# A change to a kernel

A Trainium2 kernel in raw Bass. Each change is traced through the code before it is run; then its result is given, and at the end why.

## The inputs

From the reference program:

~~~python
D_MODEL = 1024
BATCH = 1
SEQ = 1024
DEPTH = 2
DEC_BATCH = 8
DEC_SEQ = 8
PAST_LEN = 8192
PAGE_SIZE = 128
N_EVEN = (DEPTH + 1) // 2
N_ODD = DEPTH // 2
HG_HEADS = 4
HG_KDIM = 128
HG_VDIM = D_MODEL // 2 // HG_HEADS
HG_QDIM = HG_HEADS * HG_KDIM
HG_WIDTH = HG_HEADS * HG_VDIM
MLA_HEADS = 4
QK_NOPE = 128
QK_ROPE = 64
V_HEAD = 128
Q_LORA = 384
KV_LORA = 256
LAT_DIM = KV_LORA + QK_ROPE
MLA_WIDTH = MLA_HEADS * V_HEAD
MLA_SCALE = (QK_NOPE + QK_ROPE) ** -0.5
ROPE_THETA = 10000.0
Q_BLOCK = 128
NEG_BIG = -1e30
TINY = 1e-30
GLA_HEADS = 4
GLA_KEY = D_MODEL // 2
GLA_VAL = D_MODEL
GLA_HK = GLA_KEY // GLA_HEADS
GLA_HV = GLA_VAL // GLA_HEADS
GATE_RANK = 16
GATE_TAU = 16.0
D_FF = 4 * D_MODEL
CHUNK = 64
EPS = 1e-6
EVEN_SPLIT = [HG_QDIM, HG_QDIM, HG_WIDTH, HG_WIDTH, Q_LORA, KV_LORA, QK_ROPE]
EVEN_COLS = sum(EVEN_SPLIT)
ODD_SPLIT = [GLA_KEY, GLA_KEY, GLA_VAL, GLA_VAL, GATE_RANK]
ODD_COLS = sum(ODD_SPLIT)
kernel_name = 'hybrid_hgrn2_mla_gla_decode_step'
~~~

The reference program's inputs, by name, type and shape:

~~~text
x_prompt: float32 [1, 1024, 1024]
x_sample: float32 [8, 8, 1024]
cache_mla: float32 [1, 640, 128, 320]
state_hgrn: float32 [1, 8, 4, 128, 128]
state_gla: float32 [1, 8, 4, 128, 256]
page_table: int32 [8, 64]
norm_mix: float32 [2, 1024]
norm_mlp: float32 [2, 1024]
norm_final: float32 [1024]
w_in_even: float32 [1, 1024, 2752]
lower_bounds: float32 [1, 512]
hgrn_norm: float32 [1, 128]
q_norm: float32 [1, 384]
w_uq: float32 [1, 384, 768]
kv_norm: float32 [1, 256]
w_uk: float32 [1, 4, 256, 128]
w_uv: float32 [1, 4, 256, 128]
w_out_even: float32 [1, 1024, 1024]
w_in_odd: float32 [1, 1024, 3088]
w_alpha2: float32 [1, 16, 512]
b_alpha: float32 [1, 512]
gla_norm: float32 [1, 256]
w_out_odd: float32 [1, 1024, 1024]
w_up: float32 [2, 1024, 4096]
w_down: float32 [2, 4096, 1024]
~~~

## The kernel

This version passes the check below. Parts that the changes do not touch are left out, as marked.

~~~python
import math
from contextlib import ExitStack
import numpy as np
import concourse.bass as bass
from concourse import mybir
F32 = mybir.dt.float32
F32R = mybir.dt.float32r
I32 = mybir.dt.int32
ACT = mybir.ActivationFunctionType
ALU = mybir.AluOpType
AX = mybir.AxisListType
P = 128
D = 1024
KD = D // P
SEQ = 1024
NB, TS = 8, 8
NS = NB * TS
T = SEQ + NS
HEADS = 4
# ... lines 20 to 24 left out
Q_LORA, KV_LORA, ROPE = 384, 256, 64
LAT = KV_LORA + ROPE
PAGES = 64
# ... lines 28 to 33 left out
LEVELS = [1, 2, 4, 8, 16, 32, 64]
Z_Q, Z_F, Z_I, Z_G, Z_CQ, Z_CKV, Z_KR = 0, 512, 1024, 1536, 2048, 2432, 2688
# ... lines 36 to 49 left out
    def sb(self, name, shape, dt=F32):
        return self.stack.enter_context(self.nc.sbuf_tensor(f"{self.name}_{name}", shape, dt))
# ... lines 52 to 55 left out
    def ps(self, name, shape, dt=F32):
        return self.stack.enter_context(self.nc.psum_tensor(f"{self.name}_{name}", shape, dt))
    def sem(self, name):
        self.sems.append(self.nc.alloc_semaphore(f"{self.name}_{name}"))
        return self.sems[-1]
# ... lines 61 to 196 left out
    def __init__(self, s, K, sq, own=None):
        self.K, self.sq, self.own = K, sq, own
# ... lines 199 to 229 left out
        self.K, self.sq = K, sq
# ... lines 231 to 283 left out
    for step in range(KD + LAG):
# ... lines 285 to 303 left out
def mlp_stage(nc, K, name, norm, w_up, w_down, following):
    PAIRS, HALF = FF // (2 * P), T // 2
    C = HALF // 2
    N = len(PRODUCTS)
    at = {p: n for n, p in enumerate(PRODUCTS)}
    BLOCKS, GROUPS = PAIRS // 2, KD // 2
    UNITS = BLOCKS * GROUPS
# ... lines 311 to 317 left out
    STEPS_UP = len(UP)
    DOWN = [(v, p) for v in range(UNITS) for p in PRODUCTS]
    STEPS = STEPS_UP + len(DOWN)
# ... lines 321 to 327 left out
    with Stage(nc, name) as s:
# ... lines 329 to 331 left out
        sums = s.sb("sums", [P, 2, 4 * P])
# ... lines 333 to 388 left out
        def slot(i):
            if i < STEPS_UP:
                return slot_of_cut(cut(i))
            k = (i - STEPS_UP) % SLOTS_DOWN
            return [w[:, k // 2, (k % 2) * 2 * P:(k % 2 + 1) * 2 * P].rearrange("p (k n) -> p k n", n=P) for w in (w_hi, w_lo)]
# ... lines 394 to 426 left out
        FIRST_FORMS = {1: (0, 0), 2: (1, 0), 3: (1, 1), B12: (0, 1)}
# ... lines 428 to 687 left out
        def _(dve):
# ... lines 689 to 692 left out
            def x_low(p):
                n = place[p]
                for kt in range(4):
                    dve.wait_ge(xhi_done, 4 * HIGHS.index(p) + kt + 1)
                    if p in FIRST_FORMS:
                        odd, half = FIRST_FORMS[p]
# ... lines 699 to 714 left out
            def form(p, kt):
# ... lines 716 to 842 left out
        def _(pe):
# ... lines 844 to 917 left out
            for v, p in DOWN:
# ... lines 919 to 921 left out
                of, q = {1: (v - 2, 4), 2: (v - 1, 2), 6: (v, 1), 5: (v - 1, 3), 7: (v, 6), 3: (v, 5), 4: (v, 7)}[p]
# ... lines 923 to 937 left out
def even_stage(nc, K, M, following):
    GROUPS = [("q", i) for i in range(HEADS)] + [("cq", i) for i in range(3)] + [("ckv", i) for i in range(2)] + [("kr", 0)]
# ... lines 940 to 942 left out
    at = {name: g for g, name in enumerate(GROUPS)}
# ... lines 944 to 949 left out
    with Stage(nc, "even") as s:
# ... lines 951 to 953 left out
        bank = [[s.ps(f"bank{i}{c}", [P, 512]) for c in range(NC)] for i in range(2)]
# ... lines 955 to 960 left out
        sums = [K.xT[:, 6, :], K.xT[:, 7, :]]
# ... lines 962 to 967 left out
        M.z_stored = [16 * len(STORED[i::2]) for i in range(2)]
# ... lines 969 to 974 left out
        LATENTS = dict(q=(0, 3, Q_LORA, norm_q), kv=(3, 2, KV_LORA, norm_kv))
# ... lines 976 to 1014 left out
        def _(act):
# ... lines 1016 to 1024 left out
            def squares(n, name):
                slot, count, _, _ = LATENTS[name]
# ... lines 1027 to 1066 left out
        def _(dve):
# ... lines 1068 to 1099 left out
            def normalise(n, name):
                slot, count, _, weight = LATENTS[name]
# ... lines 1102 to 1162 left out
def latent_stage(nc, K, M):
# ... lines 1164 to 1177 left out
    at = {name: n for n, (name, _) in enumerate(USES)}
# ... lines 1179 to 1183 left out
    with Stage(nc, "latent") as s:
# ... lines 1185 to 1191 left out
        filled, read_act, read_dve = s.sem("filled"), s.sem("read_act"), s.sem("read_dve")
# ... lines 1193 to 1196 left out
        hq, logf, hk, sig = (K.xT[:, i, :] for i in (M.HQ, M.LOGF, M.HK, M.SIG))
        block = s.block()
        x_rot = [M.qpe[:, 0, :], M.qpe[:, 1, :], M.kpe]
        def bank_of(name):
            return ring[at[name] % RB]
# ... lines 1202 to 1223 left out
        def _(pe):
# ... lines 1225 to 1247 left out
            for n in range(8):
                h, side = n // 2, n % 2
# ... lines 1250 to 1382 left out
def prompt_attention_stage(nc, K, M):
# ... lines 1384 to 1391 left out
    with Stage(nc, "pattn") as s:
# ... lines 1393 to 1397 left out
        S = [s.ps(f"S{i}", [P, SEQ]) for i in range(2)]
# ... lines 1399 to 1401 left out
        scored, masked, topped, ntopped = s.sem("scored"), s.sem("masked"), s.sem("topped"), s.sem("ntopped")
# ... lines 1403 to 1406 left out
        pages, unit = s.sb("pages", [P, NB * PAGES], I32), s.sb("unit", [P, 1])
        table_in, index_made, starts_in, q_silu, clamped = (s.sem(n) for n in (
# ... lines 1409 to 1423 left out
        def _(pool):
            parts = M.index.shape[1] * P // pages.shape[1] // 8
            pool.wait_ge(table_in, 32)
            for n in range(parts):
                of = slice(32 * n, 32 * n + 32)
# ... lines 1429 to 1434 left out
            hq = K.xT[:, M.HQ, :]
# ... lines 1436 to 1441 left out
        def _(dve):
# ... lines 1443 to 1465 left out
            def running_sum():
                logf = K.xT[:, M.LOGF, :]
# ... lines 1468 to 1514 left out
        def _(pe):
            def score(n):
# ... lines 1517 to 1526 left out
                for c, (k0, kn) in enumerate(chunks):
                    side = own if not wide(n) else c
                    of = slice(ROPE * side, ROPE * side + ROPE)
# ... lines 1530 to 1534 left out
                last.then_inc(scored, 1)
# ... lines 1536 to 1564 left out
            keep_running(pe, K, S[0], 5)
def even_mix_stage(nc, K, M):
    Q = HEADS * TS
    GR, BL = 4, 4
    STEPS = NB * PAGES // (GR * BL)
    PER = STEPS // NB
# ... lines 1571 to 1578 stand in the diff
    C = SEQ // P
    L, LS, UC = len(LEVELS) + 1, 4, 4
    SLOTS = 2 * STEPS // HEADS
    LEAD = 4
# ... lines 1583 to 1585 left out
    def banks_in_order():
        uses = [(("k", 0, u), "D" if u in DVE_UNITS else "A") for u in range(UNITS)]
# ... lines 1588 to 1602 left out
        for step in range(STEPS):
# ... lines 1604 to 1611 left out
    at = {name: n for n, (name, _) in enumerate(USES)}
# ... lines 1613 to 1616 left out
            copies[reader] += 1
            copied_at[name] = copies[reader]
    def sigmoids_at(step):
# ... lines 1620 to 1628 stand in the diff
        nm_new = s.sb("nm_new", [Q, NB])
        newmask = p[0:Q, :].rearrange("q (b t) -> q b t", b=NB)
        sn = pT[0:Q, :, :].rearrange("q n t -> q (n t)").rearrange("q (b t) -> q b t", b=NB)
        hq, logf, hk, hb, soft, q_dec = (K.xT[:, i, :] for i in (M.HQ, M.LOGF, M.HK, M.HB, 4, 5))
        x = [K.xT[:, 6, :], K.xT[:, 7, :]]
        gate_sig, ho = x
        dec = s.sb("dec", [P, 2, T])
        sq, rstd = dec[:, 0, :], dec[:, 1, :]
        vg = s.sb("vg", [P, T])
        k_tok, v_tok = s.sb("k_tok", [P, C + 1, P]), s.sb("v_tok", [P, C + 1, P])
# ... lines 1639 to 1644 stand in the diff
        KB = [s.ps(f"KB{i}", [P, 512]) for i in range(KT)]
# ... lines 1646 to 1652 stand in the diff
        scored, gm_made, topped, expd, rescaled = (s.sem(n) for n in ("scored", "gm_made", "topped", "expd", "rescaled"))
        valued, gathered = s.sem("valued"), s.sem("gathered")
        sn_made, sn_masked, sn_topped, nm_made, pn_made = (s.sem(n) for n in (
            "sn_made", "sn_masked", "sn_topped", "nm_made", "pn_made"))
        h_const, h_norm, f_in, q_in, v_in, gate_in, s0_in = (s.sem(n) for n in (
            "h_const", "h_norm", "f_in", "q_in", "v_in", "gate_in", "s0_in"))
        ho_stored, s0_stored, state_stored, row_back = (s.sem(n) for n in ("ho_stored", "s0_stored", "state_stored", "row_back"))
# ... lines 1660 to 1662 left out
        q_silu, q_ready, logged, clamped, b_made, k_diff, expb_out, k_decay = (s.sem(n) for n in (
            "q_silu", "q_ready", "logged", "clamped", "b_made", "k_diff", "expb_out", "k_decay"))
        q_dec_made, k_dec_made, diffed, decayed, x_made, paired, a_out = (s.sem(n) for n in (
            "q_dec_made", "k_dec_made", "diffed", "decayed", "x_made", "paired", "a_out"))
        s_made, h_valued, h_o_out, rstd_out, own_made, us_out = (s.sem(n) for n in (
            "s_made", "h_valued", "h_o_out", "rstd_out", "own_made", "us_out"))
        gate_made, normed, final, last_made = (s.sem(n) for n in ("gate_made", "normed", "final", "last_made"))
        s.take_over(M.o_stored)
        block = s.block()
        def row(base, h):
            return slice(base + h * P, base + (h + 1) * P)
        def half(ap, m, second):
            n = ap.shape[-1]
# ... lines 1676 to 1679 left out
        def ring_slot(i):
            return M.lat[:, i, :] if i < M.AHEAD else lat[:, i - M.AHEAD, :]
        def latents(step, j):
# ... lines 1683 to 1688 stand in the diff
            kind, h, n = name if len(name) == 3 else (*name, 0)
            if kind == "U":
                return s_made, C * h + UC * n + UC
            if kind == "S":
                return us_out, 2 * h + n + 1
# ... lines 1694 to 1734 stand in the diff
            sp.wait_ge(diffed, 7 * HEADS)
            sp.wait_ge(ho_stored, 16 * (HEADS - 1))
            for h in range(HEADS - 1):
                sp.dma_start(K.xT[:, h, :], K.mix[row(0, h), :]).then_inc(row_back, 16)
            for h, free in enumerate((None, None, (h_valued, 2 * HEADS), (gate_made, HEADS))):
                if free is not None:
                    sp.wait_ge(*free)
                sp.dma_start(K.xT[:, 3 + h, 0:SEQ], K.mix[row(4 * P, h), 0:SEQ]).then_inc(row_back, 16)
            store_s0(HEADS - 1)
            sp.wait_ge(state_stored, 16 * HEADS)
            sp.wait_ge(s0_stored, 16 * HEADS)
            sp.wait_ge(row_back, 16 * (2 * HEADS - 1))
        @block.gpsimd
        def _(pool):
            with nc.allow_non_contiguous_dma(reason="norm weights, once"):
                pool.dma_start(w_norm[:], K.hgrn_norm[0].rearrange("(c p) -> p c", p=P)).then_inc(h_norm, 16)
            def fetch(step):
                for j in range(GR):
                    g = step * GR + j
                    pool.indirect_dma_start(ring_slot(g % RING), None, cached_rows(K),
                                            bass.IndirectOffsetOnAxis(ap=index[:, g:g + 1], axis=0)).then_inc(lat_in[g % RING], 16)
            def prepare_q(h):
                pool.wait_ge(q_sig, h)
                pool.tensor_tensor(hq, hq, soft, ALU.mult).then_inc(q_silu, 1)
                pool.wait_ge(q_silu, h)
                pool.tensor_scalar(hq, hq, P ** -0.5, None, ALU.mult).then_inc(q_ready, 1)
            def difference(h, n):
                if n == 0:
                    if h:
                        pool.wait_ge(b_made, h)
                        pool.wait_ge(*filled(("m", h - 1, NC - 1)))
                if n == 1 and h:
                    pool.wait_ge(normed, h)
                if n >= 2:
                    pool.wait_ge(x_made, 7 * h + n - 1)
# ... lines 1770 to 1774 left out
            def own_values(h):
                pool.wait_ge(*emptied(("v", h, 2)))
                if h:
                    pool.wait_ge(*filled(("S", h - 1, 1)))
                pool.tensor_tensor(v_own[:], v_tok[0:NS, C:C + 1, :].broadcast_to([NS, NB, P]),
                                   own[:].unsqueeze(2).broadcast_to([NS, NB, P]), ALU.mult).then_inc(own_made, 1)
            def gate_silu(h):
                pool.wait_ge(gate_sigged, h + 1)
                pool.tensor_tensor(vg[:], vg[:], gate_sig, ALU.mult).then_inc(gate_made, 1)
            def slot(n):
                for h in range(HEADS):
                    own_slot = n + LEAD - SLOTS * h
                    if own_slot == -1 and h:
                        prepare_q(h)
                    if 4 <= own_slot <= 10:
                        difference(h, own_slot - 4)
                    if own_slot == 11:
                        own_values(h)
                    if own_slot == 14:
                        gate_silu(h)
# ... lines 1795 to 1802 left out
            for step in range(STEPS):
                slot(2 * step)
                if step and step + 2 < STEPS:
                    pool.wait_ge(valued, step)
                    fetch(step + 2)
                slot(2 * step + 1)
        @block.tensor
        def _(pe):
            def bank(name):
                if at[name] >= KT:
                    pe.wait_ge(*emptied(USES[at[name] - KT][0]))
# ... lines 1814 to 1841 stand in the diff
                pe.wait_ge(expd, step + 1)
                for n in range(BL):
                    end = pe.transpose(b[:, n * P:(n + 1) * P], p[:, n * P:(n + 1) * P], K.ident[:])
# ... lines 1845 to 1850 stand in the diff
                    if 2 * (step + 1) == SLOTS * h + 16 - LEAD:
                        pe.wait_ge(h_o_out, h + 1)
                    if h and 2 * (step + 1) == SLOTS * h + 4 - LEAD:
                        pe.wait_ge(a_out, L * h + 1)
                for r in range(BL):
                    for j in range(GR):
                        end = pe.matmul(O[j * Q:(j + 1) * Q, 0:KV_LORA], pT[:, place[r], j * Q:(j + 1) * Q],
                                        latents(step, j)[:, r * LAT:r * LAT + KV_LORA], start=(r == 0), stop=(r == BL - 1))
# ... lines 1859 to 1867 left out
            def level(h, li):
# ... lines 1869 to 1874 left out
                else:
                    pe.wait_ge(x_made, 7 * h + li)
                    pe.wait_ge(a_out, L * h + li)
# ... lines 1878 to 1886 left out
                end.then_inc(paired, 1)
# ... lines 1888 to 1924 left out
            def slot(n):
                for h in range(HEADS):
                    own_slot = n + LEAD - SLOTS * h
                    if own_slot == first_level_at(h):
                        level(h, 0)
                    if 7 <= own_slot <= 13:
                        level(h, own_slot - 6)
                    if own_slot == VALUES_AT:
                        pe.wait_ge(v_in, 16 * h + 16)
                        turn_tokens(h, "v", vg)
                    if own_slot == 9:
                        pe.wait_ge(k_dec_made, h + 1)
                        turn_tokens(h, "d", soft)
                    if own_slot == 11:
                        chunk_states(h, 0)
                    if own_slot == 13:
                        chunk_states(h, 1)
                    if own_slot == 15:
                        head_values(h)
                    if own_slot == 17:
                        head_end(h)
            for b in range(NB):
                for c, w in ((0, P), (1, P), (2, ROPE)):
                    k = M.ckv_new[:, c, :] if c < 2 else M.kpe_new[0:ROPE, :]
                    end = pe.matmul(S[0:Q, b * NS:(b + 1) * NS], M.qs[0:w, c, b, :, :].rearrange("p h t -> p (h t)"), k,
                                    start=(c == 0), stop=(c == 2))
# ... lines 1951 to 1957 stand in the diff
                score(step)
                slot(2 * step)
# ... lines 1960 to 1966 left out
                if later:
                    for u in range(2, UNITS):
                        turn_keys(step + 1, u)
                slot(2 * step + 1)
            turn_p(STEPS - 1)
            value(STEPS - 1)
        @block.scalar
        def _(act):
            def copy_keys(step, u):
# ... lines 1976 to 1982 stand in the diff
                    act.wait_ge(*filled(("p", step - 1)))
                sums = den if step % PER == 0 else gsum
                act.activation(p[:], S[:], ACT.Exp, bias=nm[:, step:step + 1], scale=SCALE,
# ... lines 1986 to 1989 left out
            def copy_p(step):
                act.wait_ge(*filled(("p", step)))
# ... lines 1992 to 1995 left out
                act.activation(pT[:].rearrange("p n q -> p (n q)"), bank_of(("p", step))[:], ACT.Copy).then_inc(read_act, 1)
            def sigmoids(h):
                if h:
                    act.wait_ge(f_in, 16 * h)
                if h:
                    act.wait_ge(x_made, 7 * h)
                    act.wait_ge(k_dec_made, h)
                    act.wait_ge(paired, L * (h - 1) + 1)
                    act.wait_ge(*filled(("d", h - 1, 2)))
                act.activation(hk, logf, ACT.Sigmoid, scale=-1.0).then_inc(k_sig, 1)
                if h:
                    act.wait_ge(q_in, 16 * h)
                act.activation(soft, hq, ACT.Sigmoid).then_inc(q_sig, 1)
                act.wait_ge(k_sig, h)
                act.activation(logf, logf, ACT.Sigmoid).then_inc(f_sig, 1)
            def gate_sigmoid(h):
                act.wait_ge(gate_in, 16 * h + 16)
                act.wait_ge(paired, L * h + L)
                act.activation(gate_sig, vg[:], ACT.Sigmoid).then_inc(gate_sigged, 1)
            def log_gate(h):
                act.wait_ge(f_clamped, h)
                act.activation(logf, logf, ACT.Ln).then_inc(logged, 1)
            def decay_forms(h):
                if h:
                    act.wait_ge(b_made, h)
# ... lines 2021 to 2064 left out
            def slot(n):
                for h in range(HEADS):
                    own_slot = n + LEAD - SLOTS * h
                    if own_slot == 16:
                        head_out(h)
                    if own_slot == 14:
                        gate_sigmoid(h)
                    if own_slot == 1 and h:
                        log_gate(h)
                    if own_slot == 4:
                        decay_forms(h)
                    if own_slot == 5:
                        key_decay(h)
                    if own_slot == VALUES_AT:
                        copy_values(h)
                    if own_slot == 9:
                        copy_decayed_keys(h)
                    if 5 <= own_slot <= 11:
                        decays(h, own_slot - 5)
                for h in range(HEADS):
                    own_slot = n + LEAD - SLOTS * h
                    if own_slot == 17:
                        mean_logs(h)
                    if own_slot == 18:
                        root(h)
            def shift(form, to, chunk, frm):
                act.activation(q[to:to + ROPE, form, :, :],
                               M.qs[frm:frm + ROPE, chunk, :, :, :].rearrange("p b h t -> p b (h t)"), ACT.Copy).then_inc(q_made, 1)
            def after_copies(n):
                for h in range(1, HEADS):
                    if n + LEAD - SLOTS * h == -2:
                        sigmoids(h)
            shift(2, 0, 2, 0)
            shift(3, ROPE, 0, 0)
            shift(4, 0, 0, ROPE)
# ... lines 2100 to 2105 stand in the diff
                slot(n)
            for b in range(NB):
                act.wait_ge(nm_made, 1)
                act.activation(pn[:, b, :], sn[:, b, :], ACT.Exp, bias=nm_new[:, b:b + 1], scale=SCALE,
                               accum_out=den_new[:, b:b + 1]).then_inc(pn_made, 1)
            for n in range(-LEAD, 0):
                slot(n)
            for step in range(STEPS):
                later = step + 1 < STEPS
# ... lines 2115 to 2125 left out
                if later:
                    for u in ACT_UNITS[1 + len(early):]:
                        copy_keys(step + 1, u)
                slot(2 * step + 1)
            copy_p(STEPS - 1)
        @block.vector
        def _(dve):
            def copy_keys(step, u):
# ... lines 2134 to 2140 stand in the diff
                out = m if step % PER == 0 else gm
                dve.tensor_reduce(out[:, col], S[:], AX.X, ALU.max).then_inc(gm_made, 1)
                dve.wait_ge(gm_made, step + 1)
                if step % PER == 0:
                    dve.tensor_scalar(nm[:, col], m[:, col], -SCALE, None, ALU.mult).then_inc(topped, 1)
                else:
                    dve.tensor_tensor(m[:, col], m[:, before], gm[:, col], ALU.max)
                    dve.tensor_scalar(nm[:, col], gm[:, col], m[:, before], -SCALE, ALU.max, ALU.mult).then_inc(topped, 1)
            def gather(step):
                col, before = slice(step, step + 1), slice(step - 1, step)
# ... lines 2151 to 2161 left out
            def mix_gate(h):
                dve.wait_ge(f_sig, h)
                dve.tensor_scalar(logf, logf, lb[:, 4, h:h + 1], lb[:, 3, h:h + 1], ALU.mult, ALU.add).then_inc(f_mixed, 1)
                dve.wait_ge(f_mixed, h)
                dve.tensor_scalar(logf, logf, TINY, None, ALU.max).then_inc(f_clamped, 1)
                dve.wait_ge(k_sig, h)
                dve.tensor_scalar(hk, hk, lb[:, 4, h:h + 1], None, ALU.mult).then_inc(k_ready, 1)
            def running_sum(h, between):
                dve.wait_ge(logged, h)
                dve.tensor_scalar(logf, logf, 0.0, None, ALU.min).then_inc(clamped, 1)
# ... lines 2172 to 2175 left out
                dve.tensor_tensor_scan(hb, starts[:], logf, 0.0, ALU.mult, ALU.add).then_inc(b_made, 1)
# ... lines 2177 to 2263 left out
            def apply_gate(h):
                dve.wait_ge(gate_made, h + 1)
                dve.wait_ge(normed, h + 1)
                dve.tensor_tensor(ho, ho, vg[:], ALU.mult).then_inc(final, 1)
            def has_running_sum(n):
                return any(n + LEAD - SLOTS * h == 3 for h in range(1, HEADS))
            def slot(n, last_keys=None):
                for h in range(HEADS):
                    own_slot = n + LEAD - SLOTS * h
                    if own_slot == -1 and h:
                        mix_gate(h)
                    if own_slot == 3 and h:
                        running_sum(h, last_keys)
                    if own_slot == 4:
                        to_chunk_end(h)
                    if own_slot == 5:
                        decayed_queries(h)
                    if own_slot == 6:
                        decayed_keys(h)
                    if own_slot == (4 if h else 7):
                        keep(h, 0)
                    if 8 <= own_slot <= 14:
                        keep(h, own_slot - 7)
                    if 6 <= own_slot <= 12:
                        scale(h, own_slot - 6)
                    if own_slot == 18:
                        normalise(h)
                for h in range(HEADS):
                    if n + LEAD - SLOTS * h == 19:
                        apply_gate(h)
            def bank_slot(n):
                for h in range(HEADS):
                    own_slot = n + LEAD - SLOTS * h
                    if own_slot == 11:
                        states(h, 0)
                    if own_slot == 13:
                        states(h, 1)
# ... lines 2301 to 2307 stand in the diff
                dve.wait_ge(fold_made, n - 1)
                dve.tensor_tensor(fold[:], fold[:], K.ident[:, n * Q:(n + 1) * Q], ALU.add).then_inc(fold_made, 1)
            for u in DVE_UNITS:
                copy_keys(0, u)
            dve.wait_ge(mask_in, 16)
            dve.wait_ge(sn_made, 1)
            dve.tensor_tensor(sn, S[0:Q, :].rearrange("p (b t) -> p b t", b=NB), newmask, ALU.add).then_inc(sn_masked, 1)
# ... lines 2315 to 2340 left out
def odd_stage(nc, K, G, following):
    GROUPS = [("R", 0), ("R", 1), ("A", 0), ("R", 2), ("R", 3), ("R", 4)]
# ... lines 2343 to 2347 left out
    at = {name: g for g, name in enumerate(GROUPS)}
# ... lines 2349 to 2352 left out
    FORMS = len(LEVELS) + 2
    K_DEC, Q_DEC = len(LEVELS), len(LEVELS) + 1
    LS = 4
# ... lines 2356 to 2373 left out
    with Stage(nc, "odd") as s:
# ... lines 2375 to 2377 left out
        bank = [[s.ps(f"bank{i}{c}", [P, 512]) for c in range(NC)] for i in range(2)]
# ... lines 2379 to 2394 left out
        gate_in, starts_in, logit_made, biased = (s.sem(n) for n in ("gate_in", "starts_in", "logit_made", "biased"))
        abs_out, sig_out, soft_out, log_sig, clamped, b_made = (s.sem(n) for n in (
# ... lines 2397 to 2407 left out
        def form(h, n):
# ... lines 2409 to 2522 left out
        def _(dve):
# ... lines 2524 to 2564 left out
            def scale(h, n):
# ... lines 2566 to 2572 left out
                if n == Q_DEC:
                    C = SEQ // P
# ... lines 2575 to 2671 left out
def gla_stage(nc, K, G):
    VC = 2
    V = VC * P
    C = SEQ // P
    L, LS = len(LEVELS) + 1, 4
    ITEMS, FB, RB = L + 1, G.FB, 5
    K_DEC, Q_DEC = len(LEVELS), len(LEVELS) + 1
    UC = 512 // V
    SLOTS = L
# ... lines 2681 to 2711 left out
    at = {name: n for n, (name, _) in enumerate(USES)}
# ... lines 2713 to 2717 left out
    with Stage(nc, "gla") as s:
# ... lines 2719 to 2724 left out
        state, s0 = s.sb("state", [P, C, V]), s.sb("s0", [P, 2, NB, V])
# ... lines 2726 to 2728 left out
        HB, PB = s.ps("HB", [P, C, P]), s.ps("PB", [P, 512])
        ring = [s.ps(f"R{i}", [P, 512]) for i in range(RB)]
        pair = [PB[0:NS, 0:NS], PB[0:NS, NS:2 * NS]]
        f_in = [s.sem(f"f_in{i}") for i in range(FB)]
        norm_in, cleared, own4_made = s.sem("norm_in"), s.sem("cleared"), s.sem("own4_made")
        k_in, v_in, q_in, gate_in, s0_in = (s.sem(n) for n in ("k_in", "v_in", "q_in", "gate_in", "s0_in"))
        filled, read_act, read_dve = s.sem("filled"), s.sem("read_act"), s.sem("read_dve")
        paired, a_out, s_made, o_read, o_summed, own_made, us_made = (s.sem(n) for n in (
            "paired", "a_out", "s_made", "o_read", "o_summed", "own_made", "us_made"))
        rstd_out, gate_made, normed, final = (s.sem(n) for n in ("rstd_out", "gate_made", "normed", "final"))
        state_stored = s.sem("state_stored")
        s0_stored, last_gate_in = [s.sem(f"s0_stored{i}") for i in range(2)], s.sem("last_gate_in")
# ... lines 2741 to 2745 left out
        def bank_of(name):
            return ring[at[name] % RB]
# ... lines 2748 to 2824 left out
        def _(pool):
# ... lines 2826 to 2845 left out
            def store_state(h):
                pool.wait_ge(s_made, C * h + C)
                pool.dma_start(K.gla_prompt[h, :, :], state[:, C - 1, :]).then_inc(state_stored, 16)
            def store_s0(h):
                pool.wait_ge(us_made, 4 * h + 4)
                pool.dma_start(K.gla_sample[:, h, :, :].rearrange("b k v -> k b v"), s0[:, h % 2, :, :]).then_inc(s0_stored[h % 2], 16)
# ... lines 2852 to 2866 left out
        def _(pe):
# ... lines 2868 to 2915 left out
            def values(h, part):
                vc, side = part // 2, part % 2
# ... lines 2918 to 2920 left out
                for n in range(4):
                    c = 4 * side + n
                    out, of = b[:, n * P:(n + 1) * P], slice(vc * P, (vc + 1) * P)
# ... lines 2924 to 2928 left out
            def sample_values(h):
# ... lines 2930 to 2933 left out
                for vc in range(VC):
                    out, of = b[:, vc * NS:(vc + 1) * NS], slice(vc * P, (vc + 1) * P)
# ... lines 2936 to 2973 left out
        def _(act):
            def value_out(h, part):
                vc, side = part // 2, part % 2
# ... lines 2977 to 3129 left out
def even_out_stage(nc, K, M, following):
    N, GR = KD, 4
    Q = HEADS * TS
# ... lines 3133 to 3146 left out
        bank = [[s.ps(f"bank{i}{c}", [P, 512]) for c in range(NC)] for i in range(2)]
# ... lines 3148 to 3359 left out
def odd_out_stage(nc, K, G, following):
    N, VC, LAST = KD, 2, 6
    V = VC * P
    with Stage(nc, "oddout") as s:
# ... lines 3364 to 3366 left out
        bank = [[s.ps(f"bank{i}{c}", [P, 512]) for c in range(NC)] for i in range(2)]
# ... lines 3368 to 3373 left out
        o_summed, mean_made, logged, rstd_out, normed, final = (s.sem(n) for n in (
# ... lines 3375 to 3517 left out
        M = Kit()
        def keep(on, name, shape, dt=F32):
            return on.enter_context(nc.sbuf_tensor(f"mla_{name}", shape, dt))
        M.wuv, M.rows_new = keep(stack, "wuv", [P, 2, HEADS, P]), keep(stack, "rows_new", [NS, LAT])
        M.ckv_new, M.kpe_new = keep(stack, "ckv_new", [P, 2, NS]), keep(stack, "kpe_new", [P, NS])
        M.qs = keep(stack, "qs", [P, 3, NB, HEADS, TS])
        M.AHEAD = 4
        M.HQ, M.LOGF, M.HK, M.HB, M.SIG = 0, 1, 2, 3, 6
        M.lb = keep(stack, "lb", [P, 5, HEADS])
        M.lat, M.index = keep(stack, "lat", [P, M.AHEAD, 4 * LAT]), keep(stack, "index", [P, NB * PAGES // 4], I32)
# ... lines 3528 to 3538 left out
        Q, M.PER = HEADS * TS, PAGES // 16
        M.fold, M.acc = keep(stack, "fold", [P, Q]), keep(stack, "acc", [P, NB, KV_LORA])
        M.m, M.den = keep(stack, "m", [P, NB * M.PER]), keep(stack, "den", [P, NB * M.PER])
        M.pn, M.m_new, M.den_new = keep(stack, "pn", [Q, NB, NS]), keep(stack, "m_new", [Q, NB]), keep(stack, "den_new", [Q, NB])
        even_mix_stage(nc, K, M)
        even_out_stage(nc, K, M, following)
def second_mixer(nc, K, between, following):
    with ExitStack() as stack:
        G = Kit()
        def keep(name, shape, dt=F32):
# ... lines 3549 to 3552 left out
        L = len(LEVELS) + 1
# ... lines 3554 to 3561 left out
        def keep(name, shape, dt=F32):
            return stack.enter_context(nc.sbuf_tensor(name, shape, dt))
        K.xT = keep("xT", [P, KD, T])
        K.ident, K.ones = keep("ident", [P, P]), keep("ones", [P, P])
        K.norms, K.eps = keep("norms", [P, 4, KD]), keep("eps", [P, 1])
        K.first, K.acc = keep("first", [P, KD * P]), keep("acc", [P, T])
# ... lines 3568 to 3577 left out
def constants():
    f = np.float32
    pos = np.concatenate([np.arange(SEQ)] + [PAGES * P + np.arange(TS)] * NB)
    inv = (ROPE_THETA ** (-np.arange(ROPE // 2) / (ROPE // 2))).astype(f)
    ang = (pos.astype(f)[None, :] * inv[:, None]).astype(np.float64)
    cos = np.tile(np.cos(ang), (4, 1)).astype(f)
    sin = np.tile(np.concatenate([-np.sin(ang), np.sin(ang)]), (2, 1)).astype(f)
    rot = np.zeros((P, P), f)
    rot[np.arange(P) ^ (ROPE // 2), np.arange(P)] = 1
    i = np.arange(P)
    s, t = i[:, None], i[None, :]
    causal = np.where(t <= s, 0, NEG).astype(f)
    tok, row = np.arange(NS), np.arange(HEADS * TS)
    seen = ((tok[None, None, :] // TS == np.arange(NB)[None, :, None])
            & (tok[None, None, :] % TS <= (row % TS)[:, None, None]))
    pairs = [s == t] + [(s // (2 * m) == t // (2 * m)) & (s % (2 * m) < m) & (t % (2 * m) >= m) for m in LEVELS]
    starts = np.ones((P, T), f)
    starts[:, 0:SEQ:P] = 0
    starts[:, SEQ::TS] = 0
    return dict(c_ident=np.eye(P, dtype=f), c_cos=cos, c_sin=sin, c_rot=rot, c_causal=causal,
# ... lines 3598 to 3603 stand in the diff
               gla_state_sample=(1, NB, HEADS, P, 2 * P))
def bind(nc, a, o):
# ... lines 3606 to 3611 stand in the diff
    K.w_up, K.w_down, K.w_uq, K.w_uk, K.w_uv = a["w_up"], a["w_down"], a["w_uq"], a["w_uk"], a["w_uv"]
    K.q_norm, K.kv_norm, K.hgrn_norm, K.gla_norm = a["q_norm"], a["kv_norm"], a["hgrn_norm"], a["gla_norm"]
    K.lower_bounds, K.w_alpha2, K.b_alpha = a["lower_bounds"], a["w_alpha2"], a["b_alpha"]
    K.c_ident, K.c_cos, K.c_sin, K.c_rot, K.c_causal = a["c_ident"], a["c_cos"], a["c_sin"], a["c_rot"], a["c_causal"]
    K.c_newmask, K.c_levels, K.c_starts, K.c_own = a["c_newmask"], a["c_levels"], a["c_starts"], a["c_own"]
    K.c_unit = a["c_unit"]
    K.z = nc.dram_tensor("projections", [Z_ROWS, T], F32, kind="Internal").ap()
    K.mix = nc.dram_tensor("mixed", [D, T], F32, kind="Internal").ap()
    K.forms = nc.dram_tensor("forms", [HEADS, len(LEVELS) + 2, P, T], F32, kind="Internal").ap()
    K.hidden = nc.dram_tensor("hidden", [len(PRODUCTS), FF // (2 * P), P, T // 2], F32, kind="Internal").ap()
    K.x_save = nc.dram_tensor("residual", [P, KD, T], F32, kind="Internal").ap()
    K.y_prompt, K.y_sample = o["y_prompt"][0], o["y_sample"].rearrange("b t d -> (b t) d")
    K.rows_prompt = o["mla_rows_prompt"][0, 0]
    K.rows_sample = o["mla_rows_sample"][0].rearrange("b t c -> (b t) c")
    K.hgrn_prompt, K.hgrn_sample = o["hgrn_state_prompt"][0, 0], o["hgrn_state_sample"][0]
    K.gla_prompt, K.gla_sample = o["gla_state_prompt"][0, 0], o["gla_state_sample"][0]
    return K
def kernel(**inputs):
# ... lines 3630 to 3636 stand in the diff
    program(nc, bind(nc, a, o))
    result = run_bass_kernel_spmd(nc, [arrays], core_ids=[0]).results[0]
    return tuple(result[f"out_{n}"] for n in OUTPUTS)
~~~

## The check

Each version is built for the chip and then run in the instruction-level simulator with its race detector on. The run must end, and the outputs must be finite and agree with the reference within bounds. A version can fail by a data race, a semaphore race, a deadlock, NaN or inf, wrong values, a read of memory that it has not written, or a refusal by the build. The simulator fills memory that was never written with NaN and refuses most reads of bytes that still belong to an earlier tile.

## Change 1, to the kernel above

~~~diff
--- before.py
+++ after.py
@@ -1571,8 +1571,10 @@
     GROUPS = STEPS * GR
     RING = 12
     KT = 4
-    UNITS = 10
-    ACT_UNITS, DVE_UNITS = (0, 2, 4, 5, 7, 8, 9), (1, 3, 6)
+    COME = (3,)
+    NCOME = len(COME)
+    UNITS = 8
+    ACT_UNITS, DVE_UNITS = (0, 2, 4, 5, 7), (1, 3, 6)
     FORMS = (0, 1, 2, 2, 3, 4)
     ROWF = BL * LAT
     place = [(n % 2) * 2 + n // 2 for n in range(BL)]
@@ -1620,9 +1622,10 @@
         return any(2 * step + LEAD - SLOTS * h == 14 for h in range(HEADS))
     with Stage(nc, "mix") as s:
         lat = s.sb("lat", [P, RING - M.AHEAD, ROWF])
-        keys = s.sb("keys", [P, UNITS, 512])
+        keys = s.sb("keys", [P, 3 * 5 * 256])
+        kd = s.sb("kd", [P, 2, 4 * NCOME, LAT])
         index = M.index
-        q = s.sb("q", [P, 6, NB, Q])
+        q = s.sb("q", [P, 7, NB, Q])
         fold, acc, m, den, pn, m_new, den_new = M.fold, M.acc, M.m, M.den, M.pn, M.m_new, M.den_new
         p, pT = s.sb("p", [P, 512]), s.sb("pT", [P, BL, P])
         gm, nm, alpha, gsum = (s.sb(n, [P, STEPS]) for n in ("gm", "nm", "alpha", "gsum"))
@@ -1639,6 +1642,7 @@
         a = s.sb("a", [P, C + 1, P])
         state, s0 = s.sb("state", [P, C, P]), s.sb("s0", [P, NB, P])
         v_own = s.sb("v_own", [NS, NB, P])
+        pages = nc.alloc_sbuf_tensor_at("mix_pages", [P, NB * P], I32, offset=nc.sbuf_base - 4 * NB * P)[NS:NS + 1, 0:NB * PAGES]
         levels, starts, own = s.sb("levels", [P, L, P], I32), s.sb("starts", [P, T]), s.sb("own", [NS, NB])
         last_dec = s.sb("last_dec", [P, C + NB])
         w_norm, lb = s.sb("w_norm", [P, 1]), M.lb
@@ -1646,7 +1650,8 @@
         S, O, HB = s.ps("S", [P, 512]), s.ps("O", [P, 512]), s.ps("HB", [P, C, P])
         pair = [O[0:NS, 256:256 + NS], O[0:NS, 256 + NS:256 + 2 * NS]]
         o_sample = O[:, 256 + 2 * NS:256 + 3 * NS]
-        mask_in = s.sem("mask_in")
+        mask_in, table_in = s.sem("mask_in"), s.sem("table_in")
+        kd_in = [s.sem(f"kd_in{i}") for i in range(2)]
         lat_in = [s.sem(f"lat_in{i}") for i in range(RING)]
         q_made, fold_made = s.sem("q_made"), s.sem("fold_made")
         turned, read_act, read_dve = s.sem("turned"), s.sem("read_act"), s.sem("read_dve")
@@ -1683,6 +1688,12 @@
             return ring_slot((step * GR + j) % RING)
         def bank_of(name):
             return KB[at[name] % KT]
+        def unit_width(u):
+            return 512 if u < 7 else 256
+        def wait_rows(pe, step, j):
+            g = step * GR + j
+            if g >= M.AHEAD:
+                pe.wait_ge(lat_in[g % RING], 16 * (g // RING + (g % RING >= M.AHEAD)))
         def filled(name):
             return turned, at[name] + 1
         def emptied(name):
@@ -1694,41 +1705,77 @@
             return (read_dve if kind == "k" and n in DVE_UNITS else read_act), copied_at[name]
         @block.sync
         def _(sp):
+            def fetch_keys(step):
+                if step >= 2:
+                    sp.wait_ge(scored, step - 1)
+                for n in range(NCOME):
+                    for i in range(4):
+                        c = step * 16 + 4 * COME[n] + i
+                        page = sp.value_load(pages[0:1, c:c + 1], min_val=0, max_val=K.cache_turned.shape[0] - 1)
+                        sp.dma_start(kd[:, step % 2, 4 * n + i, :],
+                                     K.cache_turned[bass.ds(page, 1), :, :].rearrange("a p c -> p (a c)")).then_inc(kd_in[step % 2], 16)
+            def store_s0(h):
+                sp.wait_ge(us_out, 2 * h + 2)
+                sp.dma_start(K.hgrn_sample[:, h, :, :].rearrange("b k v -> k b v"), s0[:]).then_inc(s0_stored, 16)
+            def store_o(h):
+                sp.wait_ge(final, h + 1)
+                sp.dma_start(K.mix[row(0, h), :], ho).then_inc(ho_stored, 16)
+            def next_state(h):
+                store_s0(h - 1)
+                sp.wait_ge(s0_stored, 16 * h)
+                sp.dma_start(s0[:], K.state_hgrn[0][:, h, :, :].rearrange("b k v -> k b v")).then_inc(s0_in, 16)
+            def next_gate(h):
+                if h:
+                    sp.wait_ge(b_made, h)
+                sp.dma_start(logf, K.z[row(Z_F, h + 1), :]).then_inc(f_in, 16)
+            def next_value(h):
+                store_o(h - 1)
+                sp.dma_start(vg[:], K.z[row(Z_I, h), :]).then_inc(v_in, 16)
+            def output_gate(h):
+                sp.wait_ge(*filled(("v", h, 2)))
+                sp.dma_start(vg[:], K.z[row(Z_G, h), :]).then_inc(gate_in, 16)
+            def next_query(h):
+                sp.wait_ge(x_made, 7 * h + 7)
+                sp.wait_ge(paired, L * h + 1)
+                sp.wait_ge(q_dec_made, h + 1)
+                sp.dma_start(hq, K.z[row(Z_Q, h + 1), :]).then_inc(q_in, 16)
+            def store_state(h):
+                sp.wait_ge(s_made, C * h + C)
+                sp.dma_start(K.hgrn_prompt[h, :, :], state[:, C - 1, :]).then_inc(state_stored, 16)
+            def slot(n):
+                for h in range(HEADS):
+                    own_slot = n + LEAD - SLOTS * h
+                    if own_slot == 1 and h:
+                        next_state(h)
+                    if own_slot == 2 and h + 1 < HEADS:
+                        next_gate(h)
+                    if own_slot == 2 and h:
+                        next_value(h)
+                    if own_slot == 5:
+                        output_gate(h)
+                    if own_slot == 12 and h + 1 < HEADS:
+                        next_query(h)
+                    if own_slot == 14:
+                        store_state(h)
+            sp.dma_start(pages, K.page_table).then_inc(table_in, 16)
             sp.dma_start(newmask, K.c_newmask).then_inc(mask_in, 16)
             sp.dma_start(starts[:], K.c_starts).then_inc(h_const, 16)
+            sp.wait_ge(table_in, 16)
+            fetch_keys(0)
             sp.dma_start(levels[:], K.c_levels).then_inc(h_const, 16)
             sp.dma_start(own[:], K.c_own).then_inc(h_const, 16)
             sp.dma_start(vg[:], K.z[row(Z_I, 0), :]).then_inc(v_in, 16)
             for i in range(2):
                 sp.wait_ge(M.o_stored[i], 16 * HEADS // 2)
             sp.dma_start(s0[:], K.state_hgrn[0][:, 0, :, :].rearrange("b k v -> k b v")).then_inc(s0_in, 16)
-            def store_s0(h):
-                sp.wait_ge(us_out, 2 * h + 2)
-                sp.dma_start(K.hgrn_sample[:, h, :, :].rearrange("b k v -> k b v"), s0[:]).then_inc(s0_stored, 16)
-            def store_o(h):
-                sp.wait_ge(final, h + 1)
-                sp.dma_start(K.mix[row(0, h), :], ho).then_inc(ho_stored, 16)
-            for h in range(HEADS):
-                if h:
-                    store_s0(h - 1)
-                    sp.wait_ge(s0_stored, 16 * h)
-                    sp.dma_start(s0[:], K.state_hgrn[0][:, h, :, :].rearrange("b k v -> k b v")).then_inc(s0_in, 16)
-                if h + 1 < HEADS:
-                    if h:
-                        sp.wait_ge(b_made, h)
-                    sp.dma_start(logf, K.z[row(Z_F, h + 1), :]).then_inc(f_in, 16)
-                if h:
-                    store_o(h - 1)
-                    sp.dma_start(vg[:], K.z[row(Z_I, h), :]).then_inc(v_in, 16)
-                sp.wait_ge(*filled(("v", h, 2)))
-                sp.dma_start(vg[:], K.z[row(Z_G, h), :]).then_inc(gate_in, 16)
-                if h + 1 < HEADS:
-                    sp.wait_ge(x_made, 7 * h + 7)
-                    sp.wait_ge(paired, L * h + 1)
-                    sp.wait_ge(q_dec_made, h + 1)
-                    sp.dma_start(hq, K.z[row(Z_Q, h + 1), :]).then_inc(q_in, 16)
-                sp.wait_ge(s_made, C * h + C)
-                sp.dma_start(K.hgrn_prompt[h, :, :], state[:, C - 1, :]).then_inc(state_stored, 16)
+            fetch_keys(1)
+            for n in range(-LEAD, 0):
+                slot(n)
+            for step in range(STEPS):
+                slot(2 * step)
+                if step + 2 < STEPS:
+                    fetch_keys(step + 2)
+                slot(2 * step + 1)
             sp.wait_ge(x_made, 7 * HEADS)
             sp.wait_ge(paired, L * HEADS)
             sp.wait_ge(*filled(("d", HEADS - 1, 2)))
@@ -1814,28 +1861,36 @@
                 return bank_of(name)
             def turn_keys(step, u):
                 b = bank(("k", step, u))
-                side, part_of = u // 5, u % 5
-                if part_of == 0:
-                    for j in (2 * side, 2 * side + 1):
-                        g = step * GR + j
-                        if g >= M.AHEAD:
-                            pe.wait_ge(lat_in[g % RING], 16 * (g // RING + (g % RING >= M.AHEAD)))
-                for i in range(4):
+                if u == 0:
+                    wait_rows(pe, step, 0)
+                    wait_rows(pe, step, 1)
+                if u == 5:
+                    wait_rows(pe, step, 2)
+                for i in range(unit_width(u) // P):
+                    j, part_of = (i // 2, u) if u < 5 else (2, 2 * (u - 5) + i // 2)
                     col = (i % 2) * 2 * LAT + part_of * P
-                    end = pe.transpose(b[:, i * P:(i + 1) * P], latents(step, 2 * side + i // 2)[:, col:col + P], K.ident[:])
+                    end = pe.transpose(b[:, i * P:(i + 1) * P], latents(step, j)[:, col:col + P], K.ident[:])
                 end.then_inc(turned, 1)
             def score(step):
                 b = step // PER
                 pe.wait_ge(*emptied(("k", step, ACT_UNITS[-1])))
                 pe.wait_ge(*emptied(("k", step, DVE_UNITS[-1])))
+                pe.wait_ge(kd_in[step % 2], 64 * NCOME * (step // 2 + 1))
                 if step:
                     pe.wait_ge(expd, step)
                 for f, part_of in enumerate(FORMS):
-                    odd = f // 3
+                    odd, c = f // 3, f % 3
                     for j in range(GR):
-                        end = pe.matmul(S[j * Q:(j + 1) * Q, odd * 256:(odd + 1) * 256], q[:, f, b, :],
-                                        keys[:, 5 * (j // 2) + part_of, (j % 2) * 256:(j % 2) * 256 + 256],
-                                        start=(f == 0), stop=(f == len(FORMS) - 1))
+                        out = S[j * Q:(j + 1) * Q, odd * 256:(odd + 1) * 256]
+                        if j in COME:
+                            n = COME.index(j)
+                            col = c * P + (odd * 64 if c < 2 else 0)
+                            turned_in = kd[:, step % 2, 4 * n:4 * n + 4, col:col + 64]
+                            end = pe.matmul(out.rearrange("q (r g u) -> q r g u", r=2, u=32), q[:, 6 if f == 5 else c, b, :],
+                                            turned_in.rearrange("p g (r u) -> p r g u", u=32), start=(f == 0), stop=(f == len(FORMS) - 1))
+                        else:
+                            col = part_of * 512 + j * 256 if j < 2 else 5 * 512 + part_of * 256
+                            end = pe.matmul(out, q[:, f, b, :], keys[:, col:col + 256], start=(f == 0), stop=(f == len(FORMS) - 1))
                 end.then_inc(scored, 1)
             def turn_p(step):
                 b = bank(("p", step))
@@ -1845,6 +1900,8 @@
                 end.then_inc(turned, 1)
             def value(step):
                 pe.wait_ge(*emptied(("p", step)))
+                for j in COME:
+                    wait_rows(pe, step, j)
                 if step:
                     pe.wait_ge(gathered, step)
                 for h in range(HEADS):
@@ -1951,7 +2008,7 @@
             end.then_inc(sn_made, 1)
             for u in range(UNITS):
                 turn_keys(0, u)
-            pe.wait_ge(q_made, 9)
+            pe.wait_ge(q_made, 11)
             pe.wait_ge(sn_masked, 1)
             for step in range(STEPS):
                 later = step + 1 < STEPS
@@ -1976,7 +2033,8 @@
                 act.wait_ge(*filled(("k", step, u)))
                 if step:
                     act.wait_ge(scored, step)
-                act.activation(keys[:, u, :], bank_of(("k", step, u))[:], ACT.Copy).then_inc(read_act, 1)
+                w = unit_width(u)
+                act.activation(keys[:, u * 512:u * 512 + w], bank_of(("k", step, u))[:, 0:w], ACT.Copy).then_inc(read_act, 1)
             def exponentials(step):
                 act.wait_ge(topped, step + 1)
                 if step:
@@ -2100,6 +2158,7 @@
             shift(4, ROPE, 1, 0)
             shift(5, 0, 1, ROPE)
             shift(5, ROPE, 2, ROPE)
+            shift(6, ROPE, 2, ROPE)
             for u in ACT_UNITS:
                 copy_keys(0, u)
             for n in range(-2 - LEAD, -LEAD):
@@ -2134,7 +2193,8 @@
                 dve.wait_ge(*filled(("k", step, u)))
                 if step:
                     dve.wait_ge(scored, step)
-                dve.tensor_copy(keys[:, u, :], bank_of(("k", step, u))[:]).then_inc(read_dve, 1)
+                w = unit_width(u)
+                dve.tensor_copy(keys[:, u * 512:u * 512 + w], bank_of(("k", step, u))[:, 0:w]).then_inc(read_dve, 1)
             def maxima(step):
                 col, before = slice(step, step + 1), slice(step - 1, step)
                 dve.wait_ge(scored, step + 1)
@@ -2301,7 +2361,8 @@
                     if own_slot == 17:
                         sample_states(h)
             dve.memset(q[ROPE:P, 2, :, :], 0.0).then_inc(q_made, 1)
-            dve.memset(q[0:ROPE, 3, :, :], 0.0).then_inc(q_made, 1)
+            for form in (3, 6):
+                dve.memset(q[0:ROPE, form, :, :], 0.0).then_inc(q_made, 1)
             dve.tensor_copy(q[:, 0:2, :, :], M.qs[:, 0:2, :, :, :].rearrange("p c b h t -> p c b (h t)")).then_inc(q_made, 1)
             dve.tensor_tensor(fold[:], K.ident[:, 0:Q], K.ident[:, Q:2 * Q], ALU.add).then_inc(fold_made, 1)
             for n in (2, 3):
@@ -3598,6 +3659,12 @@
                 c_newmask=np.where(seen, 0, NEG).astype(f), c_levels=np.stack(pairs, 1).astype(np.int32),
                 c_starts=starts, c_own=(tok[:, None] // TS == np.arange(NB)[None, :]).astype(f),
                 c_unit=(i % 32).astype(f)[:, None])
+def turned_pages(cache):
+    pages = cache[0].reshape(-1, 32, 2, 2, LAT).transpose(0, 4, 3, 2, 1).reshape(-1, LAT, P)
+    out = np.empty((pages.shape[0], P, LAT), cache.dtype)
+    out[:, :, 0:P], out[:, :, P:2 * P] = pages[:, 0:P], pages[:, P:2 * P]
+    out[:, 0:ROPE, 2 * P:], out[:, ROPE:P, 2 * P:] = pages[:, 2 * P:LAT, 0:64], pages[:, 2 * P:LAT, 64:P]
+    return out
 OUTPUTS = dict(y_prompt=(1, SEQ, D), y_sample=(NB, TS, D), mla_rows_prompt=(1, 1, SEQ, LAT),
                mla_rows_sample=(1, NB, TS, LAT), hgrn_state_prompt=(1, 1, HEADS, P, P),
                hgrn_state_sample=(1, NB, HEADS, P, P), gla_state_prompt=(1, 1, HEADS, P, 2 * P),
@@ -3606,6 +3673,7 @@
     K = Kit()
     K.x_prompt, K.x_sample = a["x_prompt"][0], a["x_sample"].rearrange("b t d -> (b t) d")
     K.cache, K.page_table = a["cache_mla"][0], a["page_table"].rearrange("(a b) p -> a (b p)", a=1)
+    K.cache_turned = a["cache_turned"]
     K.state_hgrn, K.state_gla = a["state_hgrn"], a["state_gla"]
     K.norm_mix, K.norm_mlp, K.norm_final = a["norm_mix"], a["norm_mlp"], a["norm_final"]
     K.w_in_even, K.w_out_even, K.w_in_odd, K.w_out_odd = a["w_in_even"], a["w_out_even"], a["w_in_odd"], a["w_out_odd"]
@@ -3630,7 +3698,7 @@
     import concourse.bacc as bacc
     from concourse.bass_utils import run_bass_kernel_spmd
     nc = bacc.Bacc("TRN2", target_bir_lowering=False, num_devices=1)
-    arrays = {f"in_{n}": np.ascontiguousarray(x) for n, x in {**inputs, **constants()}.items()}
+    arrays = {f"in_{n}": np.ascontiguousarray(x) for n, x in {**inputs, **constants(), "cache_turned": turned_pages(inputs["cache_mla"])}.items()}
     a = {n[3:]: nc.dram_tensor(n, x.shape, mybir.dt.from_np(x.dtype), kind="ExternalInput").ap()
          for n, x in arrays.items()}
     o = {n: nc.dram_tensor(f"out_{n}", shape, F32, kind="ExternalOutput").ap() for n, shape in OUTPUTS.items()}
~~~

### Trace

1. The diff, in order.
- Constants: `COME = (3,)`, `UNITS` 10 to 8, `ACT_UNITS` to five units.
- Buffers: `keys` becomes flat [P, 3840]. `kd` [P, 2, 4, 320] is new, and `q` gains form 6.
- `pages` is laid over the 4096 bytes below `nc.sbuf_base`, right after `v_own`.
- Semaphores: `table_in` and `kd_in[2]` are new.
- Helpers: `unit_width` and `wait_rows`.
- SP: the per-head loop becomes `slot(n)`, with `fetch_keys` interleaved.
- PE: `turn_keys` and `score` are re-indexed, `value` waits for the rows of j = 3, and `q_made` goes from 9 to 11.
- ACT and DVE: copies use `unit_width`, with `shift(6, …)` and one more memset.
- Host: `turned_pages` and the new input `cache_turned`.

2. Units and key columns. For u = 0..4, i = 0..3 gives j = i // 2, part u and destination u*512 + j*256 + (i%2)*128. `score` reads `part_of * 512 + j * 256`, which is equal. For u = 5 the parts are 0 and 1, for u = 6 they are 2 and 3, and for u = 7 (width 256) the part is 4. The destination is 2560 + part*256, as `5 * 512 + part_of * 256` reads. The last column is 3584 + 256 = 3840, the exact size. Every column that is read is copied once.

3. Does the host layout give the same token order? A gathered row holds four tokens 4t+r, with r = 2a + b. The old S column is b*256 + a*128 + page_i*32 + t. `reshape(-1, 32, 2, 2, LAT).transpose(0, 4, 3, 2, 1)` makes the page column b*64 + a*32 + t. `col` takes odd*64 for c < 2, so it selects b. `"p g (r u) -> p r g u"` orders a, page, t, and the output split `(r g u)` is the same order. At c = 2 both parities sit in column 256, with b = 0 on partitions 0..63 and b = 1 on 64..127. Form 2 is zero on the upper half. Form 6 is zero on the lower half and is chosen for f = 5. The products agree with the old ones.

4. Do pages and gathers match? `c = step * 16 + 4 * COME[n] + i` is page 4g + i for g = 4*step + 3. The line that fills partition block 32n of `M.index` is left out. The visible `of = slice(32 * n, 32 * n + 32)` with four parts fits it but does not prove it.

5. `q_made`: memsets of forms 2, 3 and 6 give 3, the copy gives 1, and seven shifts give 7. The sum is 11, so `pe.wait_ge(q_made, 11)` covers form 6 too.

6. PSUM bits. For j = 3, f = 0 starts in bank S on partitions 96..127 and clears that quadrant. f = 3 writes columns 256..511 with clear bits and overwrites. The matmul is K = 128, M = 32, N = 256 within one bank. The moving operand and the output are written with three free dimensions, inside the four-dimensional layout the Trainium skill's SBUF page describes.

7. `kd_in`. Each step adds four DMAs of 16, so 64. Step 0 waits 64, step 1 waits 64 on the other semaphore, step 2 waits 128, and step 31 waits 64*16 = 1024. Can step 2's completions fill step 0's count? `fetch_keys(2)` waits `scored` 1, and score(0) had already waited for 64. The same increment protects the buffer from being overwritten while it is read. The skill's DMA page warns about shared semaphores when a partial count is awaited. Here the full total is awaited and the next group cannot yet be in flight.

8. `lat_in` waits. Rows j = 0, 1 are awaited at u = 0, and j = 2 at u = 5. Row j = 3 is now first read by `value`, after `wait_rows(pe, step, j)`. For step 1, g = 7: slot 7 waits 16. For step 3, g = 15: slot 3 waits 16. For step 31, g = 127: slot 7 waits 16*11. `fetch(step + 2)` reuses a slot only after `valued` reaches step, so no later gather increments early.

9. Can SP block? SLOTS = 16, and head h is at n = 16h − 4 + own. Before even slot 2s, SP has issued keys up to step s+1. Before odd slot 2s+1 it has issued them up to s+2.
- `next_state(1)` at n = 13 needs `us_out` 2, from `sample_states` at n = 13.
- `next_gate(1)` at n = 14 needs `b_made` 1, at n = 15. `next_value(1)` there needs `final` 1, also at n = 15. Step 7's keys are needed, and step 8's are already issued.
- `output_gate(0)` at n = 1 needs the v transposes at `VALUES_AT`, whose value is left out. Keys are issued to step 2, so engine slots through n = 5 are reachable.
- `next_query(0)` at n = 8 needs `x_made` 7 from `scale(0, 6)`, at n = 8. `sigmoids(1)` needs `q_in` at n = 10.
- `store_state(0)` at n = 10 needs states made at n = 9.
- For h = 3, own slot 14 is n = 58, inside the loop. `final` 4 comes at n = 63, and the tail does not hold back keys, since step 31's were fetched after slot 58.

`fetch_keys(s+2)` waits for score(s), which precedes PE slot 2s. The needed DMAs were issued at earlier slots, so no cycle appears.

10. `pages`. `v_own` occupies 8*128*4 = 4096 bytes on partitions 0..63, and `pages` takes partition 64 of those bytes. They are disjoint by partition. The DMA increments `table_in` by 16, and `sp.wait_ge(table_in, 16)` stands before the first `value_load`. `levels` is allocated above if the placed tensor leaves `sbuf_base` alone, which the printed lines do not show.

11. Space in bytes.
- K: 34816+1024+128+4+4096+4352 = 44420.
- M, printed tensors: 40976.
- Mix: lat 40960, keys 15360, kd 10240, q 7168, p and pT 4096, statistics 544, dec 8704, vg 4352, k_tok and v_tok 9216, a 4608, state, s0, v_own and levels 16384, starts 4352, and 100 small. That is 126084.

The total is 211480 against about 208 KiB, so about 1,300 remain. Small-tensor rounding takes little of that. The sum fits narrowly, while a separate 2048-byte table would not have fitted.

12. Early writes while attention stores are still in flight. `kd` lies at mix offsets 56320..66560, formerly the end of keys and q. `pages` lies at 113440 on, formerly `levels`. Those bytes were written before the `M.o_stored` wait in the passing order too, so they held no source of those stores. Tiles such as `vg` and `a` also moved by 6144 bytes, and the store's source tile is in left-out lines, so this stays a residual risk.

13. Bank order. The bodies of `banks_in_order` and `early` are left out. The visible users derive from `UNITS`, `ACT_UNITS` and `DVE_UNITS`, and `score` waits for units 7 and 6, the last of each engine.

14. Weighing. No fault is established by the printed lines. The riskiest new access is the `kd` DMA refill against the score matmuls, closed by `sp.wait_ge(scored, step - 1)` and the `kd_in` wait. What remains is the narrow space margin, the placed tensor and the moved tiles. The forecast is a pass.

Verdict before the run: it passes the check (chance of passing: 75 in 100).

### Result

The version passed the check. It also gave the right result on a Trainium2 chip.

## Why change 1 passed

A near version failed with a data race:

~~~text
PsumBankConflict: PSUM bank conflict (core 0): PE WRITE(mix_S) and the earlier PE WRITE(mix_S) both use PSUM bank 4, partitions 96-127, and nothing orders them: the earlier instruction is PE instruction #2383 and engine PE is only synchronized with PE instructions through #2371. PSUM collision: two Tensor Engine matmuls from different row tiles (stationary operands at SBUF partitions 0 and 64, tiling mode 64x32) write the same PSUM bank quadrant (partitions 96-127 and 96-127) without ordering. The PE array runs different row tiles of one tiling mode concurrently; on trn2 this is NRT error 1004 (PSUM_COLLISION) at 4 or more fp32 columns per matmul and silently wrong sums at 1-2 columns.
[cut]
~~~

From that version to this one (the hunks that bear on the fault; 2 others are left out):

~~~diff
--- before.py
+++ after.py
@@ -1624,7 +1624,7 @@
         lat = s.sb("lat", [P, RING - M.AHEAD, ROWF])
         keys = s.sb("keys", [P, 3 * 5 * 256])
-        kd, pages = s.sb("kd", [P, 2, 4 * NCOME, LAT]), s.sb("pages", [1, NB * PAGES], I32)
+        kd = s.sb("kd", [P, 2, 4 * NCOME, LAT])
         index = M.index
-        q = s.sb("q", [P, 6, NB, Q])
+        q = s.sb("q", [P, 7, NB, Q])
         fold, acc, m, den, pn, m_new, den_new = M.fold, M.acc, M.m, M.den, M.pn, M.m_new, M.den_new
         p, pT = s.sb("p", [P, 512]), s.sb("pT", [P, BL, P])
@@ -1884,8 +1885,7 @@
                         if j in COME:
                             n = COME.index(j)
-                            of = slice(0, P) if c < 2 else slice(ROPE * odd, ROPE * odd + ROPE)
                             col = c * P + (odd * 64 if c < 2 else 0)
-                            turned_in = kd[of, step % 2, 4 * n:4 * n + 4, col:col + 64]
-                            end = pe.matmul(out.rearrange("q (r g u) -> q r g u", r=2, u=32), q[of, 5 if f == 5 else c, b, :],
+                            turned_in = kd[:, step % 2, 4 * n:4 * n + 4, col:col + 64]
+                            end = pe.matmul(out.rearrange("q (r g u) -> q r g u", r=2, u=32), q[:, 6 if f == 5 else c, b, :],
                                             turned_in.rearrange("p g (r u) -> p r g u", u=32), start=(f == 0), stop=(f == len(FORMS) - 1))
                         else:
@@ -2009,5 +2009,5 @@
             for u in range(UNITS):
                 turn_keys(0, u)
-            pe.wait_ge(q_made, 9)
+            pe.wait_ge(q_made, 11)
             pe.wait_ge(sn_masked, 1)
             for step in range(STEPS):
@@ -2159,4 +2159,5 @@
             shift(5, 0, 1, ROPE)
             shift(5, ROPE, 2, ROPE)
+            shift(6, ROPE, 2, ROPE)
             for u in ACT_UNITS:
                 copy_keys(0, u)
@@ -2361,5 +2362,6 @@
                         sample_states(h)
             dve.memset(q[ROPE:P, 2, :, :], 0.0).then_inc(q_made, 1)
-            dve.memset(q[0:ROPE, 3, :, :], 0.0).then_inc(q_made, 1)
+            for form in (3, 6):
+                dve.memset(q[0:ROPE, form, :, :], 0.0).then_inc(q_made, 1)
             dve.tensor_copy(q[:, 0:2, :, :], M.qs[:, 0:2, :, :, :].rearrange("p c b h t -> p c b (h t)")).then_inc(q_made, 1)
             dve.tensor_tensor(fold[:], K.ident[:, 0:Q], K.ident[:, Q:2 * Q], ALU.add).then_inc(fold_made, 1)
~~~

The place where it could most easily have broken is the c = 2 product of `COME` block j = 3, with both parities' ROPE rows on different halves of `kd`. The near version contracted only 64 rows, `slice(ROPE * odd, ROPE * odd + ROPE)`. That is partitions 0..63 at f = 2 and 64..127 at f = 5. Both write `S[j * Q:(j + 1) * Q, ...]`, partitions 96-127 of one bank. The message names exactly this: stationary operands at partitions 0 and 64, mode 64x32, same bank quadrant. The f = 2 and f = 5 matmuls are the likely pair, since it gives only #2383.

The passing version writes `kd[:, step % 2, ...]` and `q[:, 6 if f == 5 else c, b, :]`, so each contraction spans 128 partitions and no 64-row tiles exist there. Form 2 is zero in `q[ROPE:P, 2, :, :]` and form 6 in `q[0:ROPE, form, :, :]`, so the other parity's rows add nothing. `shift(6, ROPE, 2, ROPE)` fills the rest. `pe.wait_ge(q_made, 11)` covers three memsets, one copy and seven shifts.

The rule comes from the message. The skill's PSUM page agrees: TensorE writes from different row tiles of one tiling mode into one bank and quadrant collide. The column range does not matter. The near version on a chip: not run.

The trace in hindsight. Steps 3 and 6 decided it: complementary zero halves and K = 128. Neither says why K = 128 is needed; row tiles are never considered, and step 14 names the `kd` refill as the riskiest access instead. Recounted: `q_made` 3 + 1 + 7 = 11; `kd_in` 64 and 1024; `lat_in` 16 * 11; printed space 211480, leaving about 1,300. Steps 4, 9, 10, 11, 12 and 13 rest partly on left-out lines or builder behaviour. The pass settles, for the checker, the doubts on page matching, fit, the placed tensor and the moved tiles; the chip run separately gave the right result.

To carry over. When a change adds TensorE matmuls that contract fewer than 128 rows, list each stationary start partition with its output bank and quadrant, and check that no two different row tiles of one tiling mode write the same one unordered.
